# A change to a kernel

A Trainium2 kernel in Tile. Each change is traced through the code before it is run; then its result is given, and at the end why.

## The inputs

From the reference program:

~~~python
D_MODEL = 1024
BATCH = 1
SEQ = 1024
DEPTH = 1
HEAD_DIM = 64
ATTN_GROUPS = ((128, 1), (512, 4), (2048, 16))
ATTN_HEADS_PER_GROUP = 4
ATTN_HEADS = ATTN_HEADS_PER_GROUP * len(ATTN_GROUPS)
ATTN_WIDTH = ATTN_HEADS * HEAD_DIM
BAND_BLOCK = 128
RET_HEADS = 6
RET_QK_DIM = 64
RET_V_DIM = 128
RET_QK_WIDTH = RET_HEADS * RET_QK_DIM
RET_V_WIDTH = RET_HEADS * RET_V_DIM
RET_CHUNK = 128
MEM_LEN = 256
MEM_HEADS = 4
MEM_HEAD_DIM = 128
MEM_WIDTH = MEM_HEADS * MEM_HEAD_DIM
N_BRANCHES = 3
IN_WIDTH = 3 * ATTN_WIDTH + 2 * RET_QK_WIDTH + 2 * RET_V_WIDTH + MEM_WIDTH
D_FF = 2816
CONV_WIDTH = 3
ROPE_THETA = 10000.0
EPS = 1e-6
NEG_INF = -1e30
kernel_name = 'hybrid_dilated_retention_memory_encoder'
_first_inputs = setup_inputs
_narrow_inputs = setup_inputs
~~~

The reference program's inputs, by name, type and shape:

~~~text
x: float32 [1, 1024, 1024]
mem: float32 [1, 256, 1024]
g_mix: float32 [1, 1024]
w_in: float32 [1, 1024, 5120]
w_mem_kv: float32 [1, 1024, 1024]
g_mem: float32 [1, 1024]
ret_decay_fwd: float32 [1, 6]
ret_decay_bwd: float32 [1, 6]
g_ret: float32 [1, 768]
w_proj_attn: float32 [1, 768, 1024]
w_proj_ret: float32 [1, 768, 1024]
w_proj_mem: float32 [1, 512, 1024]
w_gate: float32 [1, 1024, 3072]
b_gate: float32 [1, 3072]
w_out: float32 [1, 1024, 1024]
g_ffn: float32 [1, 1024]
w_up: float32 [1, 1024, 5632]
conv_w: float32 [1, 3, 5632]
conv_b: float32 [1, 5632]
w_down: float32 [1, 2816, 1024]
g_final: float32 [1024]
~~~

## The kernel

This version passes the check below.

~~~python
from contextlib import ExitStack
import numpy as np
import concourse.bass as bass
import concourse.tile as tile
from concourse import mybir
from concourse.masks import make_identity
from concourse._compat import with_exitstack
F32 = mybir.dt.float32
F32R = mybir.dt.float32r
AF = mybir.ActivationFunctionType
ALU = mybir.AluOpType
AX = mybir.AxisListType
P = 128
D = 1024
S = 1024
KT = D // P
NT = S // P
MEM = 256
DFF = 2816
NEG = -1e30
EPS = 1e-6
AH_W = 768
OFF_QA, OFF_KA, OFF_VA = 0, 768, 1536
OFF_QR, OFF_KR, OFF_VR, OFF_GR, OFF_QM = 2304, 2688, 3072, 3840, 4608
HALF = 512
PAIRS = [(g, s) for s in range(2) for g in range(3)]
def shape_tables():
    f32 = np.float32
    inv = f32(10000.0) ** (-(np.arange(0, 64, 2, dtype=f32) / f32(64)))
    ang = np.arange(S, dtype=f32)[:, None] * inv[None, :].astype(f32)
    cos, sin = np.cos(ang).T.astype(f32), np.sin(ang).T.astype(f32)
    cosT = np.tile(cos, (4, 1))
    sinT = np.concatenate([-sin, sin, -sin, sin], 0)
    i = np.arange(P)[:, None]
    j = np.arange(2 * P)[None, :]
    m = np.zeros((P, 7, P), f32)
    m[:, 0:2] = np.where(np.abs(i + 64 - j) <= 64, 0, NEG).reshape(P, 2, P)
    m[:, 2:4] = np.where(np.abs(i - j) <= 64, 0, NEG).reshape(P, 2, P)
    m[:, 4:6] = np.where(np.abs(i + 128 - j) <= 64, 0, NEG).reshape(P, 2, P)
    m[:, 6] = np.where(i // 64 == j[:, :P] // 64, 0, NEG)
    r = np.zeros((P, 4, P), f32)
    c = np.arange(P)
    r[:, 0] = np.maximum(c[None, :] - c[:, None], 0)
    r[:, 1] = np.maximum(c[:, None] - c[None, :], 0)
    r[:, 2] = (c + 1)[None, :]
    r[:, 3] = (P - c)[None, :]
    z = np.zeros((P, 12), f32)
    z[:, :6] = (P - 1 - c)[:, None]
    z[:, 6:] = c[:, None]
    return {
        "t_rope": np.ascontiguousarray(np.stack([cosT, sinT], 1).astype(f32)),
        "t_mask": m,
        "t_ret": r,
        "t_zeta": z,
    }
def merge(a, b):
    out, i, j = [], 0, 0
    while i < len(a) or j < len(b):
        if j >= len(b) or (i < len(a) and i * len(b) <= j * len(a)):
            out.append(a[i])
            i += 1
        else:
            out.append(b[j])
            j += 1
    return out
def run(steps):
    for s in steps:
        s()
def tile_chunks(w, blocks):
    return np.stack([
        w[r0:r0 + nr, c0:c0 + n].reshape(nr // P, P, n).transpose(1, 0, 2).reshape(P, -1)
        for r0, nr, c0, n in blocks
    ])
def mixer_blocks():
    r = []
    for j in range(3):
        r += [("i", 0, D, OFF_QR + P * j, P), ("i", 0, D, OFF_KR + P * j, P),
              ("i", 0, 512, OFF_VR + 256 * j, 256), ("i", 512, 512, OFF_VR + 256 * j, 256),
              ("i", 0, D, OFF_GR + 256 * j, P), ("i", 0, D, OFF_GR + 256 * j + P, P)]
    for g, s in PAIRS:
        r += [("i", 0, D, o + 256 * g + P * s, P) for o in (OFF_QA, OFF_KA, OFF_VA)]
    r += [("i", 0, D, OFF_QM + P * h, P) for h in range(2)]
    r += [("m", 0, D, P * h, P) for h in range(4)]
    r += [("m", 256 * q, 256, 512, 512) for q in range(4)]
    r += [("i", 0, D, OFF_QM + P * h, P) for h in range(2, 4)]
    return r
def mlp_blocks():
    r = []
    for g in range(DFF // 256 + 1):
        if g < DFF // 256:
            for b in (2 * g, 2 * g + 1):
                r += [("u", 0, D, b * P, P), ("u", 0, D, DFF + b * P, P)]
        if g > 0:
            r += [("d", 256 * (g - 1), 256, 0, 512), ("d", 256 * (g - 1), 256, 512, 512)]
    return r
def col_blocks(w, c0, n):
    return tile_chunks(w, [(0, w.shape[0], c0 + P * i, P) for i in range(n)])
def lay_out(i):
    w_in, kv, up, down = (i[n][0] for n in ("w_in", "w_mem_kv", "w_up", "w_down"))
    pick = {"i": w_in, "m": kv, "u": up, "d": down}
    cols = lambda v: np.asarray(v).reshape(-1, P).T
    f, b = i["ret_decay_fwd"][0], i["ret_decay_bwd"][0]
    top = np.arange(P)[:, None] < 64
    vec = [cols(i["g_mix"]), cols(i["g_mem"]), cols(i["g_ret"]), cols(i["b_gate"]), cols(i["g_ffn"]),
           cols(i["conv_w"][0, 0]), cols(i["conv_w"][0, 1]), cols(i["conv_w"][0, 2]), cols(i["conv_b"]),
           np.broadcast_to(f, (P, 6)), np.broadcast_to(b, (P, 6)), np.where(top, f, b)]
    r = {
        "x": i["x"][0], "mem": i["mem"][0],
        "vec": np.concatenate(vec, 1),
        "w_mix": np.concatenate([tile_chunks(pick[t], [blk]) for t, *blk in mixer_blocks()]),
        "w_gate": col_blocks(i["w_gate"][0], 0, 24),
        "w_pa": col_blocks(i["w_proj_attn"][0], 0, 8),
        "w_pr": col_blocks(i["w_proj_ret"][0], 0, 8),
        "w_pm": col_blocks(i["w_proj_mem"][0], 0, 8),
        "w_out": tile_chunks(i["w_out"][0], [(r0, 512, 256 * c, 256) for c in range(4) for r0 in (0, 512)]),
        "w_mlp": np.concatenate([tile_chunks(pick[t], [blk]) for t, *blk in mlp_blocks()]),
        "g_final": i["g_final"],
    }
    r.update(shape_tables())
    return {n: np.ascontiguousarray(v) for n, v in r.items()}
@with_exitstack
def encoder_block(ctx: ExitStack, tc: tile.TileContext, x, mem, vec, w_mix, w_gate, w_pa, w_pr, w_pm,
                  w_out, w_mlp, g_final, t_rope, t_mask, t_ret, t_zeta, out):
    nc = tc.nc
    PS = bass.MemoryType.PSUM
    out = out[0]
    def pool(name, **kw):
        kw.setdefault("bufs", 1)
        return tc.tile_pool(name=name, reuse_waits="tile", **kw)
    cst = ctx.enter_context(tc.tile_pool(name="cst", bufs=1))
    dram = ctx.enter_context(tc.tile_pool(name="dram", bufs=1, space=bass.MemoryType.DRAM))
    ident = cst.tile([P, P], F32, name="ident")
    make_identity(nc, ident)
    vt = cst.tile([P, 248], F32, name="vec")
    gmix, gmem, gret, bgate, gffn = vt[:, 0:8], vt[:, 8:16], vt[:, 16:22], vt[:, 22:46], vt[:, 46:54]
    cw = [vt[:, 54 + 44 * i:98 + 44 * i] for i in range(3)]
    cb = vt[:, 186:230]
    nhalf = cst.tile([P, 16], F32, name="nhalf")
    nc.gpsimd.memset(nhalf, -0.5)
    yr_d = dram.tile([768, S], F32, name="yr_d")
    ya_d = dram.tile([768, S], F32, name="ya_d")
    def mm3(o, lh, ll, rh, rl, first, last, skip=False):
        kw = dict(skip_group_check=True) if skip else {}
        nc.tensor.matmul(o, lh, rh, start=first, stop=False, **kw)
        nc.tensor.matmul(o, lh, rl, start=False, stop=False, **kw)
        nc.tensor.matmul(o, ll, rh, start=False, stop=last, **kw)
    def hilo(hi, lo, src):
        nc.scalar.copy(hi, src)
        nc.vector.tensor_sub(lo, src, hi.bitcast(F32))
    class WStream:
        def __init__(self, wp, specs, ahead=2, raw_bufs=3, bufs=3):
            self.wp, self.specs, self.raw_bufs, self.bufs = wp, specs, raw_bufs, bufs
            self.raw, self.done = [], []
            self.i, self.ahead = 0, ahead
        def _load(self):
            src, a, b = self.specs[len(self.raw)]
            t = self.wp.tile([P, a, b], F32, name="wraw", tag="wraw", bufs=self.raw_bufs)
            nc.sync.dma_start(t, src)
            self.raw.append(t)
        def _prep(self):
            i = len(self.done)
            while len(self.raw) <= i:
                self._load()
            _, a, b = self.specs[i]
            h = self.wp.tile([P, a, b], F32R, name="wh", tag="wh", bufs=self.bufs)
            l = self.wp.tile([P, a, b], F32R, name="wl", tag="wl", bufs=self.bufs)
            hilo(h, l, self.raw[i])
            self.raw[i] = None
            self.done.append((h, l))
        def preload(self, n):
            while len(self.raw) < n:
                self._load()
        def get(self):
            i = self.i
            self.i += 1
            while len(self.raw) < min(i + 1 + self.ahead, len(self.specs)):
                self._load()
            while len(self.done) < min(i + 2, len(self.specs)):
                self._prep()
            r = self.done[i]
            self.done[i] = None
            return r
    def chunk_spec(w, i, kt):
        return (w[i].rearrange("p (k c) -> p k c", k=kt), kt, w.shape[2] // kt)
    def rstd_of(pl, ssq, n, scale, bufs=2):
        r = pl.tile([P, n], F32, name="rstd", tag="rstd", bufs=bufs)
        nc.vector.tensor_scalar(r, ssq, scale, EPS, op0=ALU.mult, op1=ALU.add)
        nc.gpsimd.tensor_tensor(r, r, nhalf[:, :n], op=ALU.pow)
        return r
    def norm_rows(pl, xt, xs):
        ssq = pl.tile([P, 1], F32, name="ssq", tag="ssq", bufs=2)
        nc.scalar.activation(xs, xt, AF.Square, accum_out=ssq)
        r = rstd_of(pl, ssq, 1, 1.0 / D)
        nc.vector.tensor_scalar(xs, xt, r[:, 0:1], None, op0=ALU.mult)
    def to_T(alloc, rows, gain, k, dsth, dstl, kr=None):
        n = len(rows) * P
        pt = alloc()
        kr = k if kr is None else kr
        for i, r in enumerate(rows):
            nc.tensor.transpose(pt[:, i * P:(i + 1) * P], r[:, kr * P:(kr + 1) * P], ident)
        nc.scalar.activation(dsth, pt[:, :n], AF.Copy, scale=gain[:, k:k + 1])
        nc.vector.scalar_tensor_tensor(dstl, pt[:, :n], gain[:, k:k + 1], dsth.bitcast(F32),
                                       op0=ALU.mult, op1=ALU.subtract)
    specs = [chunk_spec(w_mix, i, nr // P) for i, (_, _, nr, _, _) in enumerate(mixer_blocks())]
    order = [(1, w_pr, 6), (0, w_pa, 6), (2, w_pm, 4)]
    for bi, wp_, kt in order:
        gt = [chunk_spec(w_gate, bi * KT + c, KT) for c in range(KT)]
        pr = [chunk_spec(wp_, c, kt) for c in range(KT)]
        specs += gt + pr if bi == 2 else [q for c in range(KT) for q in (gt[c], pr[c])]
    specs += [chunk_spec(w_out, i, 4) for i in range(8)]
    specs += [chunk_spec(w_mlp, i, nr // P) for i, (_, _, nr, _, _) in enumerate(mlp_blocks())]
    W = WStream(ctx.enter_context(pool("w_p")), specs)
    rn = ExitStack()
    n_p = rn.enter_context(pool("n_p", side="right"))
    nTh = [n_p.tile([P, S], F32R, name=f"nTh{k}", tag="n", bufs=16) for k in range(KT)]
    nTl = [n_p.tile([P, S], F32R, name=f"nTl{k}", tag="n", bufs=16) for k in range(KT)]
    pm = ExitStack()
    psA = pm.enter_context(pool("psA", space=PS))
    def acc():
        return psA.tile([P, HALF], F32, name="acc", tag="acc", bufs=3)
    psb = {}
    def small_ps(tag):
        return lambda: psb["pool"].tile([P, HALF], F32, name="ps" + tag, tag=tag, bufs=psb["bufs"][tag])
    pss, pst, psu, psy = (small_ps(t) for t in "stuy")
    def attn_psum(st, name, **bufs):
        psb["pool"] = st.enter_context(pool("ps_" + name, space=PS))
        psb["bufs"] = bufs
    pairs = PAIRS
    com = pm.enter_context(pool("com"))
    rope = com.tile([P, 2, S], F32, name="rope")
    mask = com.tile([P, 7, P], F32, name="mask")
    rett = com.tile([P, 4, P], F32, name="rett")
    zt = com.tile([P, 12], F32, name="zt")
    bp_s = ExitStack()
    attn_psum(bp_s, "ret", s=2, t=1, u=1, y=1)
    with pool("xin") as xp:
        xt = [xp.tile([P, D], F32, name=f"x{t}", tag="x", bufs=8) for t in range(NT)]
        xs = []
        nc.scalar.dma_start(vt, vec)
        for t in range(NT):
            nc.sync.dma_start(xt[t], x[t * P:(t + 1) * P, :])
            if t == 3:
                W.preload(2)
        nc.scalar.dma_start(rope, t_rope)
        nc.gpsimd.dma_start(mask, t_mask)
        nc.gpsimd.dma_start(rett, t_ret)
        nc.gpsimd.dma_start(zt, t_zeta)
        for t in range(NT):
            b = xp.tile([P, D], F32, name=f"xs{t}", tag="xs", bufs=4)
            norm_rows(com, xt[t], b)
            xs.append(b)
            if t % 4 == 3:
                h = t // 4
                for k in range(KT):
                    to_T(pst, xs, gmix, k, nTh[k][:, h * HALF:(h + 1) * HALF],
                         nTl[k][:, h * HALF:(h + 1) * HALF])
                xs = []
    lg = com.tile([P, 18], F32, name="lg")
    nc.vector.tensor_copy(lg, vt[:, 230:248])
    def sm18(nm):
        return com.tile([P, 18], F32, name=nm)
    na, ee, zz, z2, acc_ = (sm18(f"ls{i}") for i in range(5))
    nc.vector.tensor_scalar(na, lg, -1.0, None, op0=ALU.mult)
    nc.vector.tensor_tensor(na, na, lg, op=ALU.min)
    nc.scalar.activation(ee, na, AF.Exp)
    nc.vector.tensor_scalar(zz, ee, 2.0, None, op0=ALU.add)
    nc.vector.reciprocal(zz, zz)
    nc.vector.tensor_mul(zz, zz, ee)
    nc.vector.tensor_mul(z2, zz, zz)
    nc.vector.memset(acc_, 1.0 / 19)
    for m in range(17, 0, -2):
        nc.vector.tensor_mul(acc_, acc_, z2)
        nc.vector.tensor_scalar(acc_, acc_, 1.0 / m, None, op0=ALU.add)
    nc.vector.tensor_mul(acc_, acc_, zz)
    nc.vector.tensor_scalar(lg, lg, 0.0, None, op0=ALU.min)
    nc.vector.scalar_tensor_tensor(lg, acc_, -2.0, lg, op0=ALU.mult, op1=ALU.add)
    zeta = com.tile([P, 12], F32, name="zeta")
    nc.vector.tensor_mul(zeta, zt, lg[:, 0:12])
    nc.scalar.activation(zeta, zeta, AF.Exp)
    gcd = com.tile([P, 6], F32, name="gcd")
    nc.scalar.activation(gcd, lg[:, 12:18], AF.Exp, scale=float(P))
    def proj_T(evac, rh=None, rl=None):
        rh, rl = rh or nTh, rl or nTl
        box = {}
        def half(h):
            if h == 0:
                box["w"] = W.get()
            wh, wl = box["w"]
            ps = acc()
            kt = wh.shape[1]
            for k in range(kt):
                mm3(ps, wh[:, k], wl[:, k], rh[k][:, h * HALF:(h + 1) * HALF],
                    rl[k][:, h * HALF:(h + 1) * HALF], k == 0, k == kt - 1)
            evac(ps, h)
        return [lambda: half(0), lambda: half(1)]
    def perm_out(t, dil, h):
        L = S // dil
        n = HALF // dil
        return t.rearrange("p (r l) -> p r l", r=dil)[:, :, h * n:(h + 1) * n]
    def perm_in(t, dil):
        return t.rearrange("p (l r) -> p r l", r=dil)
    def rotary(dst, dil=1, scale=None):
        def ev(ps, h):
            c = slice(h * HALF, (h + 1) * HALF)
            sw = com.tile([P, HALF], F32, name="sw", tag="sw", bufs=2)
            t = com.tile([P, HALF], F32, name="rt", tag="rt", bufs=1)
            for q in range(4):
                o = q ^ 1
                nc.scalar.copy(sw[q * 32:(q + 1) * 32], ps[o * 32:(o + 1) * 32])
            if scale is None:
                nc.vector.tensor_mul(t, ps, rope[:, 0, c])
                nc.vector.tensor_mul(sw, sw, rope[:, 1, c])
            else:
                nc.vector.scalar_tensor_tensor(t, ps, scale, rope[:, 0, c], op0=ALU.mult, op1=ALU.mult)
                nc.vector.scalar_tensor_tensor(sw, sw, scale, rope[:, 1, c], op0=ALU.mult, op1=ALU.mult)
            nc.vector.tensor_add(perm_out(dst, dil, h), perm_in(t, dil), perm_in(sw, dil))
        return ev
    def copy_T(dst, dil=1):
        def ev(ps, h):
            nc.scalar.copy(perm_out(dst, dil, h), perm_in(ps, dil))
        return ev
    def qk_tile(tag):
        return com.tile([P, S], F32, name=tag, tag=tag, bufs=2)
    def dense_ret(j, st):
        st["q"], st["k"] = qk_tile("q"), qk_tile("k")
        st["v"] = [com.tile([P, NT, P], F32, name="v0", tag="v", bufs=2),
                   st["pool"].tile([P, NT, P], F32, name="v1", tag="v1", bufs=2)]
        a, b = proj_T(rotary(st["q"])), proj_T(rotary(st["k"], scale=0.125))
        steps = [a[0], b[0], a[1], b[1]]
        box = {}
        def vpart(t2):
            if t2 == 0:
                box["w"] = (W.get(), W.get())
            ps = acc()
            for i in range(2):
                t = 2 * t2 + i
                for k in range(KT):
                    wh, wl = box["w"][k // 4]
                    mm3(ps[:, i * 256:(i + 1) * 256], nTh[k][:, t * P:(t + 1) * P], nTl[k][:, t * P:(t + 1) * P],
                        wh[:, k % 4], wl[:, k % 4], k == 0, k == KT - 1)
            for i in range(2):
                nc.scalar.copy(st["v"][i][:, 2 * t2:2 * t2 + 2, :],
                               ps.rearrange("p (a i b) -> p a i b", a=2, i=2)[:, :, i])
        steps += [lambda t2=t2: vpart(t2) for t2 in range(4)]
        st["g"] = None
        def gev(i):
            def ev(ps, h):
                if st["g"] is None:
                    st["g"] = st["pool"].tile([P, 2, S], F32, name="g", tag="g", bufs=1)
                nc.scalar.copy(st["g"][:, i, h * HALF:(h + 1) * HALF], ps)
            return ev
        steps += proj_T(gev(0)) + proj_T(gev(1))
        return steps
    def attn_ret(j, st, bp):
        loc = {}
        def decays():
            dt = loc["dt"] = bp.tile([P, 2, P], F32, name="dt", tag="dt")
            xi = loc["xi"] = bp.tile([P, 2, 2, P], F32, name="xi", tag="xi")
            for i in range(2):
                h = 2 * j + i
                nc.vector.tensor_scalar(dt[:, i], rett[:, 1], lg[:, 6 + h:7 + h], None, op0=ALU.mult)
                nc.vector.scalar_tensor_tensor(dt[:, i], rett[:, 0], lg[:, h:h + 1], dt[:, i],
                                               op0=ALU.mult, op1=ALU.add)
                for d in range(2):
                    nc.scalar.activation(xi[:, i, d], rett[:, 2 + d], AF.Exp, scale=lg[:, 6 * d + h:6 * d + h + 1])
            nc.scalar.activation(dt, dt, AF.Exp)
            loc["kz"] = bp.tile([P, NT, 2, P], F32, name="kz", tag="kz")
            loc["st"] = [bp.tile([P, NT, P], F32, name="stt", tag="st", bufs=2) for _ in range(2)]
            loc["qx"] = [bp.tile([P, S], F32, name="qx", tag="qx", bufs=2) for _ in range(2)]
            loc["yn"] = bp.tile([P, NT, 2, P], F32, name="yn", tag="yn")
            loc["bn"] = bp.tile([P, 2 * NT, 6], F32, name="bn", tag="bn", bufs=2)
            loc["mv"] = bp.tile([P, 2 * NT, 2], F32, name="mv", tag="mv", bufs=2)
        def knat(b):
            ps = pst()
            for i in range(4):
                n = 4 * b + i
                nc.tensor.transpose(ps[:, i * P:(i + 1) * P], st["k"][:, n * P:(n + 1) * P], ident)
            pv = ps.rearrange("p (n c) -> p n c", n=4)
            for i in range(2):
                for d in range(2):
                    z = zeta[:, 6 * d + 2 * j + i:6 * d + 2 * j + i + 1]
                    o = loc["kz"][:, 4 * b:4 * b + 4, i, d * 64:(d + 1) * 64]
                    src = pv[:, :, i * 64:(i + 1) * 64]
                    if d == 0:
                        nc.scalar.activation(o, src, AF.Copy, scale=z)
                    else:
                        nc.vector.tensor_scalar(o, src, z, None, op0=ALU.mult)
        def kv(i, b):
            s_ = loc["st"][i]
            ps = psu()
            for a in range(4):
                n = 4 * b + a
                nc.tensor.matmul(ps[:, a * P:(a + 1) * P], loc["kz"][:, n, i, :], st["v"][i][:, n],
                                 start=True, stop=True)
            pv = ps.rearrange("p (n c) -> p n c", n=4)
            if b == 0:
                nc.gpsimd.memset(s_[0:64, 0, :], 0.0)
                nc.scalar.copy(s_[0:64, 1:5, :], pv[0:64])
                nc.scalar.copy(s_[64:P, 0:3, :], pv[64:P, 1:4])
            else:
                nc.gpsimd.memset(s_[64:P, 7, :], 0.0)
                nc.scalar.copy(s_[0:64, 5:8, :], pv[0:64, 0:3])
                nc.scalar.copy(s_[64:P, 3:7, :], pv[64:P])
        def scan(i):
            s_ = loc["st"][i]
            c = gcd[:, 2 * j + i:2 * j + i + 1]
            for n in range(2, 8):
                m = 7 - n
                nc.vector.scalar_tensor_tensor(s_[0:64, n], s_[0:64, n - 1], c[0:64], s_[0:64, n],
                                               op0=ALU.mult, op1=ALU.add)
                nc.vector.scalar_tensor_tensor(s_[64:P, m], s_[64:P, m + 1], c[64:P], s_[64:P, m],
                                               op0=ALU.mult, op1=ALU.add)
        def qxi(i, d):
            r = slice(64 * i, 64 * i + 64)
            nc.vector.tensor_tensor(
                loc["qx"][i][64 * d:64 * d + 64].rearrange("p (n c) -> p n c", c=P),
                st["q"][r].rearrange("p (n c) -> p n c", c=P),
                loc["xi"][r, i, d][:, None, :].to_broadcast([64, NT, P]), op=ALU.mult)
        def chunk(i, b):
            r = slice(64 * i, 64 * i + 64)
            ps = pss()
            pv = ps.rearrange("p (n c) -> p n c", n=4)
            for a in range(4):
                c = slice((4 * b + a) * P, (4 * b + a + 1) * P)
                nc.tensor.matmul(pv[:, a], st["k"][r, c], st["q"][r, c], start=True, stop=True)
            pr = bp.tile([P, 4, P], F32, name="pr", tag="pr", bufs=2)
            nc.vector.tensor_tensor(pr, pv, loc["dt"][:, i, None].to_broadcast([P, 4, P]), op=ALU.mult)
            yp = psy()
            yv = yp.rearrange("p (n c) -> p n c", n=4)
            for a in range(4):
                n = 4 * b + a
                nc.tensor.matmul(yv[:, a], pr[:, a], st["v"][i][:, n], start=True, stop=False)
                nc.tensor.matmul(yv[:, a], loc["qx"][i][:, n * P:(n + 1) * P], loc["st"][i][:, n, :],
                                 start=False, stop=True)
            yn = loc["yn"]
            nc.scalar.copy(yn[:, 4 * b:4 * b + 4, i], yv)
            for a in range(4):
                n = 4 * b + a
                q = 2 * n + i
                nc.vector.bn_stats(loc["bn"][:, q], yn[:, n, i])
                nc.vector.bn_aggr(loc["mv"][:, q], loc["bn"][:, q])
        def finish0():
            loc["r"] = rstd_of(bp, loc["mv"][:, :, 1], 2 * NT, 1.0)
            nc.scalar.activation(st["g"], st["g"], AF.Silu)
        def finish(b):
            yn = loc["yn"]
            pt = [pst(), pst()]
            for a in range(4):
                n = 4 * b + a
                for i in range(2):
                    q = 2 * n + i
                    nc.vector.tensor_scalar(yn[:, n, i], yn[:, n, i], loc["mv"][:, q, 0:1], loc["r"][:, q:q + 1],
                                            op0=ALU.subtract, op1=ALU.mult)
                    nc.tensor.transpose(pt[i][:, a * P:(a + 1) * P], yn[:, n, i], ident)
            for i in range(2):
                h = 2 * j + i
                o = bp.tile([P, HALF], F32, name="yo", tag="yo", bufs=2)
                nc.vector.scalar_tensor_tensor(o, pt[i], gret[:, h:h + 1], st["g"][:, i, b * HALF:(b + 1) * HALF],
                                               op0=ALU.mult, op1=ALU.mult)
                nc.gpsimd.dma_start(yr_d[h * P:(h + 1) * P, b * HALF:(b + 1) * HALF], o)
        steps = [decays, lambda: knat(0), lambda: knat(1)]
        for i in range(2):
            steps += [lambda i=i: kv(i, 0), lambda i=i: kv(i, 1), lambda i=i: scan(i)]
            steps += [lambda i=i: (qxi(i, 0), qxi(i, 1))]
        steps += [lambda i=i, b=b: chunk(i, b) for b in range(2) for i in range(2)]
        steps += [finish0]
        return steps, [lambda: None, lambda: finish(0), lambda: finish(1)]
    DIL = (1, 4, 16)
    def dense_attn(g, s, st):
        st["q"], st["k"] = qk_tile("q"), qk_tile("k")
        st["v"] = com.tile([P, S], F32, name="va", tag="v", bufs=2)
        return (proj_T(rotary(st["q"], DIL[g])) + proj_T(rotary(st["k"], DIL[g]))
                + proj_T(copy_T(st["v"], DIL[g])))
    def tiles_of(g):
        r = []
        for t in range(8):
            if g == 0:
                k0 = min(max(128 * t - 64, 0), S - 256)
                m = 2 if t == 0 else (4 if t == 7 else 0)
                r.append((128 * t, k0, 2, m))
            elif g == 1:
                r.append((128 * t, 256 * (t // 2), 2, 2 + 2 * (t % 2)))
            else:
                r.append((128 * t, 128 * t, 1, 6))
        return r
    def attn_dil(g, s, st, ap_, stats):
        loc = {}
        til = tiles_of(g)
        starts = sorted({t[1] + P * i for t in til for i in range(t[2])})
        vslot = {c: i for i, c in enumerate(starts)}
        dil = DIL[g]
        def begin():
            loc["V"] = ap_.tile([P, 11, P], F32, name="V", tag="V")
            loc["U"] = ap_.tile([P, S], F32, name="U", tag="U", bufs=4)
            loc["nm"] = ap_.tile([P, 2, 8], F32, name="nm", tag="nm", bufs=6)
            loc["l"] = ap_.tile([P, 2, 8], F32, name="l", tag="l", bufs=6)
        def vnat(b):
            ps = pst()
            cs = starts[4 * b:4 * b + 4]
            for i, c in enumerate(cs):
                nc.tensor.transpose(ps[:, i * P:(i + 1) * P], st["v"][:, c:c + P], ident)
            n = len(cs)
            nc.scalar.copy(loc["V"][:, 4 * b:4 * b + n], ps[:, :n * P].rearrange("p (a b) -> p a b", a=n))
        def tile_s(u_):
            tp, i = divmod(u_, 2)
            w = til[0][2] * P
            nk = til[0][2]
            ps = pss()
            sm = ap_.tile([P, 2, w], F32, name="sm", tag="sm", bufs=3)
            nm, l = loc["nm"], loc["l"]
            r = slice(64 * i, 64 * i + 64)
            for a in range(2):
                q0, k0, _, _ = til[2 * tp + a]
                nc.tensor.matmul(ps[:, a * w:(a + 1) * w], st["q"][r, q0:q0 + P], st["k"][r, k0:k0 + w],
                                 start=True, stop=True)
            for a in range(2):
                t = 2 * tp + a
                mi = til[t][3]
                mk = mask[:, mi:mi + nk].rearrange("p a b -> p (a b)")
                nc.vector.tensor_tensor_reduce(out=sm[:, a], in0=ps[:, a * w:(a + 1) * w], in1=mk, scale=-0.125,
                                               scalar=3e38, op0=ALU.add, op1=ALU.min,
                                               accum_out=nm[:, i, t:t + 1])
            for a in range(2):
                t = 2 * tp + a
                nc.scalar.activation(sm[:, a], sm[:, a], AF.Exp, bias=nm[:, i, t:t + 1], scale=-1.0,
                                     accum_out=l[:, i, t:t + 1])
            rl = ap_.tile([P, 2], F32, name="rl", tag="rl", bufs=3)
            nc.vector.reciprocal(rl, l[:, i, 2 * tp:2 * tp + 2])
            for a in range(2):
                nc.vector.tensor_scalar(sm[:, a], sm[:, a], rl[:, a:a + 1], None, op0=ALU.mult)
            loc[u_] = sm
        def tile_o(u_):
            tp, i = divmod(u_, 2)
            nk = til[0][2]
            sm = loc.pop(u_)
            ps = pst()
            pv = ps[:, :2 * nk * P].rearrange("p (k t q) -> p k t q", t=2, k=nk)
            for a in range(2):
                for k in range(nk):
                    nc.tensor.transpose(pv[:, k, a], sm[:, a, k * P:(k + 1) * P], ident)
            pt = ap_.tile([P, nk, 2, P], F32, name="pt_s", tag="pt_s", bufs=2)
            (nc.scalar.copy if u_ % 2 else nc.vector.tensor_copy)(pt, pv)
            if u_ % 4 == 0:
                loc["u"] = psu()
            u = loc["u"]
            for a in range(2):
                t = 2 * tp + a
                k0 = til[t][1]
                c = slice((t % 4) * P, (t % 4 + 1) * P)
                for k in range(nk):
                    nc.tensor.matmul(u[64 * i:64 * i + 64, c], loc["V"][:, vslot[k0 + k * P], 64 * i:64 * i + 64],
                                     pt[:, k, a], start=k == 0, stop=k == nk - 1)
            if u_ % 4 == 3:
                b = u_ // 4
                if dil == 1:
                    nc.scalar.copy(loc["U"][:, b * HALF:(b + 1) * HALF], u)
                else:
                    unperm(loc["U"], u, dil, b)
        def tail():
            stats[g] = (loc["U"], loc["nm"], loc["l"])
        def second(t):
            if t >= 0:
                tile_o(t)
            if t + 2 < 8:
                tile_s(t + 2)
        steps = [begin] + [lambda b=b: vnat(b) for b in range((len(starts) + 3) // 4)]
        steps += [lambda t=t: second(t) for t in range(-2, 8)] + [tail]
        return steps
    def unperm(dst, u, dil, b):
        nr = dil // 2
        o = dst.rearrange("p (l r) -> p r l", r=dil)[:, b * nr:(b + 1) * nr, :]
        nc.scalar.copy(o, u.rearrange("p (r l) -> p r l", r=nr))
    def combine(s, stats, ap_):
        loc = {}
        def lse():
            loc["lse"] = ap_.tile([P, 3, 2, 8], F32, name="lse", tag="lse")
            for g in range(3):
                nc.vector.tensor_copy(loc["lse"][:, g], stats[g][2])
            nc.scalar.activation(loc["lse"], loc["lse"], AF.Ln)
            for g in range(3):
                nc.vector.tensor_sub(loc["lse"][:, g], loc["lse"][:, g], stats[g][1])
            loc["L"] = []
        def bcast(g):
            L = ap_.tile([P, S], F32, name="L", tag="L", bufs=3)
            for b in range(2):
                W2 = ap_.tile([P, 4, 2, 64], F32, name="lw", tag="sm", bufs=3)
                nc.vector.tensor_copy(W2, loc["lse"][:, g, :, 4 * b:4 * b + 4].rearrange("p h t -> p t h")
                                      [:, :, :, None].to_broadcast([P, 4, 2, 64]))
                ps = pst()
                for a in range(4):
                    t = 4 * b + a
                    nc.tensor.transpose(ps[:, a * P:(a + 1) * P],
                                        W2[:, a].rearrange("p a b -> p (a b)"), ident)
                if DIL[g] == 1:
                    nc.scalar.copy(L[:, b * HALF:(b + 1) * HALF], ps)
                else:
                    unperm(L, ps, DIL[g], b)
            loc["L"].append(L)
        def comb(h):
            c = slice(h * HALF, (h + 1) * HALF)
            L = [t[:, c] for t in loc["L"]]
            m = ap_.tile([P, HALF], F32, name="cm", tag="sm", bufs=3)
            z = ap_.tile([P, HALF], F32, name="cz", tag="sm", bufs=3)
            nc.vector.tensor_tensor(m, L[0], L[1], op=ALU.max)
            nc.vector.tensor_tensor(m, m, L[2], op=ALU.max)
            for g in range(3):
                nc.vector.tensor_sub(L[g], L[g], m)
                nc.scalar.activation(L[g], L[g], AF.Exp)
            nc.vector.tensor_add(z, L[0], L[1])
            nc.vector.tensor_add(z, z, L[2])
            nc.vector.reciprocal(z, z)
            for g in range(3):
                U = stats[g][0]
                nc.vector.tensor_mul(L[g], L[g], z)
                nc.vector.tensor_mul(U[:, c], U[:, c], L[g])
        def store():
            for g in range(3):
                k = 2 * g + s
                nc.gpsimd.dma_start(ya_d[k * P:(k + 1) * P, :], stats[g][0])
        return [lse] + [lambda g=g: bcast(g) for g in range(3)] + [lambda: comb(0), lambda: comb(1), store]
    def mem_norm(ap_, st):
        rows = []
        for t in range(2):
            a = ap_.tile([P, D], F32, name="ma", tag="L", bufs=3)
            nc.sync.dma_start(a, mem[t * P:(t + 1) * P, :])
            ssq = com.tile([P, 1], F32, name="ssq", tag="ssq", bufs=2)
            junk = com.tile([P, D], mybir.dt.bfloat16, name="junk", tag="rt")
            nc.scalar.activation(junk, a, AF.Square, accum_out=ssq)
            r = rstd_of(com, ssq, 1, 1.0 / D)
            nc.vector.tensor_scalar(a, a, r[:, 0:1], None, op0=ALU.mult)
            rows.append(a)
        st["mh"] = ap_.tile([P, KT, MEM], F32R, name="mh", tag="mh")
        st["ml"] = ap_.tile([P, KT, MEM], F32R, name="ml", tag="ml")
        for k in range(KT):
            to_T(pst, rows, gmem, k, st["mh"][:, k], st["ml"][:, k])
    def mem_kv(st):
        def km(h):
            if h == 0:
                st["km"] = com.tile([P, 4, MEM], F32, name="km", tag="v", bufs=2)
                st["vm"] = com.tile([P, 2, HALF], F32, name="vm", tag="v", bufs=2)
            wh, wl = W.get()
            ps = acc()
            for k in range(KT):
                mm3(ps[:, :MEM], wh[:, k], wl[:, k], st["mh"][:, k], st["ml"][:, k], k == 0, k == KT - 1)
            nc.scalar.copy(st["km"][:, h], ps[:, :MEM])
        def vm(q):
            wh, wl = W.get()
            if q == 0:
                st["vps"] = [acc(), acc()]
            for t in range(2):
                for k in range(2):
                    kk = 2 * q + k
                    mm3(st["vps"][t], st["mh"][:, kk, t * P:(t + 1) * P], st["ml"][:, kk, t * P:(t + 1) * P],
                        wh[:, k], wl[:, k], kk == 0, kk == KT - 1)
                if q == 3:
                    nc.scalar.copy(st["vm"][:, t], st["vps"][t])
        return [lambda h=h: km(h) for h in range(4)], [lambda q=q: vm(q) for q in range(4)]
    def attn_mem(h, st, cp, ym):
        loc = {}
        sc = float(P) ** -0.5
        def tile_s(b):
            ps = pss()
            pv = ps.rearrange("p (t m) -> p t m", t=2)
            for a in range(2):
                t = 2 * b + a
                nc.tensor.matmul(pv[:, a], st["qm"][h][:, t * P:(t + 1) * P], st["km"][:, h], start=True, stop=True)
            mx = cp.tile([P, 2], F32, name="mx", tag="mx", bufs=3)
            l = cp.tile([P, 2], F32, name="lm", tag="lm", bufs=3)
            pr = cp.tile([P, 2, MEM], F32, name="pm", tag="pm", bufs=3)
            nc.vector.tensor_reduce(mx, pv, axis=AX.X, op=ALU.max)
            nc.vector.tensor_scalar(mx, mx, -sc, None, op0=ALU.mult)
            for a in range(2):
                nc.scalar.activation(pr[:, a], pv[:, a], AF.Exp, bias=mx[:, a:a + 1], scale=sc,
                                     accum_out=l[:, a:a + 1])
            nc.vector.reciprocal(l, l)
            for a in range(2):
                nc.vector.tensor_scalar(pr[:, a], pr[:, a], l[:, a:a + 1], None, op0=ALU.mult)
            loc[b] = pr
        def tile_o(b):
            pr = loc.pop(b)
            ps = pst()
            pv = ps.rearrange("p (k t q) -> p k t q", k=2, t=2)
            for a in range(2):
                for k in range(2):
                    nc.tensor.transpose(pv[:, k, a], pr[:, a, k * P:(k + 1) * P], ident)
            pt = cp.tile([P, 2, 2, P], F32, name="ptm", tag="ptm", bufs=3)
            nc.vector.tensor_copy(pt, pv)
            if b % 2 == 0:
                loc["u"] = psu()
            u = loc["u"]
            c = slice((b % 2) * 256, (b % 2 + 1) * 256)
            for k in range(2):
                nc.tensor.matmul(u[:, c], st["vm"][:, k, h * P:(h + 1) * P],
                                 pt[:, k].rearrange("p t q -> p (t q)"), start=k == 0, stop=k == 1)
            if b % 2 == 1:
                nc.scalar.copy(ym[h][:, (b // 2) * HALF:(b // 2 + 1) * HALF], u)
        return ([lambda: tile_s(0), lambda: tile_s(1)]
                + [lambda b=b: (tile_o(b), tile_s(b + 2) if b + 2 < 4 else None) for b in range(4)])
    bp = bp_s.enter_context(pool("ret"))
    rst = [{"pool": bp} for _ in range(3)]
    ast = [dict() for _ in pairs]
    run(dense_ret(0, rst[0]))
    carry = []
    for j in range(3):
        de = dense_ret(j + 1, rst[j + 1]) if j < 2 else dense_attn(*pairs[0], ast[0])
        main, late = attn_ret(j, rst[j], bp)
        run(merge(de, carry + main))
        carry = late
    run(carry)
    bp_s.close()
    ap_s = ExitStack()
    attn_psum(ap_s, "dil", s=2, t=2, u=1)
    ap_ = ap_s.enter_context(pool("dil"))
    stats = {}
    carry = []
    cm_ = {}
    for i, (g, s) in enumerate(pairs):
        at = carry + attn_dil(g, s, ast[i], ap_, stats)
        carry = []
        if i + 1 < len(pairs):
            de = dense_attn(*pairs[i + 1], ast[i + 1])
            if i == 1:
                de = de + [lambda: mem_norm(ap_, cm_)]
        else:
            cm_["qm"] = [qk_tile("qk"[h % 2]) for h in range(4)]
            km_steps, vm_steps = mem_kv(cm_)
            de = []
            for h in range(2):
                de += proj_T(copy_T(cm_["qm"][h]))
            de += km_steps
        run(merge(de, at))
        if g == 2:
            carry = combine(s, dict(stats), ap_)
    run(merge(vm_steps, carry))
    ap_s.close()
    ym_s = ExitStack()
    ym_p = ym_s.enter_context(pool("ym_p", side="right"))
    ym = [ym_p.tile([P, S], F32, name=f"ym{h}", tag="ym", bufs=4) for h in range(4)]
    cp_s = ExitStack()
    attn_psum(cp_s, "crs", s=2, t=2, u=1)
    cp = cp_s.enter_context(pool("crs"))
    for h in range(4):
        de = proj_T(copy_T(cm_["qm"][h + 2])) if h < 2 else []
        run(merge(de, attn_mem(h, cm_, cp, ym)))
    cp_s.close()
    pm.close()
    pg = ExitStack()
    psG = pg.enter_context(pool("psG", space=PS))
    def accg():
        return psG.tile([P, HALF], F32, name="accg", tag="accg", bufs=8)
    mg_p = ctx.enter_context(pool("mg"))
    mg = [mg_p.tile([P, S], F32, name=f"mg{c}", tag="mg", bufs=8) for c in range(KT)]
    gs = ExitStack()
    y_p = gs.enter_context(pool("y_p"))
    def y_tile(tag):
        return y_p.tile([P, S], F32R, name=tag, tag=tag, bufs=6)
    def gemm(w, rh, rl, h):
        wh, wl = w
        kt = wh.shape[1]
        ps = accg()
        c = slice(h * HALF, (h + 1) * HALF)
        for k in range(kt):
            mm3(ps, wh[:, k], wl[:, k], rh[k][:, c], rl[k][:, c], k == 0, k == kt - 1)
        return ps
    def gate_half(w, bi, c, h, sg):
        ps = gemm(w, nTh, nTl, h)
        nc.scalar.activation(sg, ps, AF.Sigmoid, bias=bgate[:, bi * KT + c:bi * KT + c + 1])
    mgh = mgl = None
    for bi, _, kt in order:
        yd = {0: ya_d, 1: yr_d, 2: None}[bi]
        yh, yl = [], []
        for k in range(kt):
            if yd is not None:
                r = W.wp.tile([P, S], F32, name="yraw", tag="wraw", bufs=3)
                nc.sync.dma_start(r, yd[k * P:(k + 1) * P, :])
            else:
                r = ym[k]
            a, b = y_tile("yh"), y_tile("yl")
            hilo(a, b, r)
            yh.append(a)
            yl.append(b)
        sgs = {}
        if bi == 2:
            for c in range(KT):
                w = W.get()
                t = (y_p.tile([P, S], F32, name="sgc", tag="yh" if c < 2 else "yl", bufs=6) if c < 4
                     else ym_p.tile([P, S], F32, name="sgc", tag="ym", bufs=4))
                for h in range(2):
                    gate_half(w, bi, c, h, t[:, h * HALF:(h + 1) * HALF])
                sgs[c] = t
            mgh = [n_p.tile([P, S], F32R, name=f"mgh{k}", tag="n", bufs=16) for k in range(KT)]
            mgl = [n_p.tile([P, S], F32R, name=f"mgl{k}", tag="n", bufs=16) for k in range(KT)]
        for c in range(KT):
            hs = [slice(h * HALF, (h + 1) * HALF) for h in range(2)]
            if bi == 2:
                sg = [sgs[c][:, s] for s in hs]
            else:
                w = W.get()
                sg = []
                for h in range(2):
                    t = y_p.tile([P, HALF], F32, name="sg", tag="sg", bufs=4)
                    gate_half(w, bi, c, h, t)
                    sg.append(t)
            w = W.get()
            for h in range(2):
                ps = gemm(w, yh, yl, h)
                m = mg[c][:, hs[h]]
                if bi == order[0][0]:
                    nc.vector.tensor_mul(m, ps, sg[h])
                else:
                    nc.vector.tensor_mul(sg[h], ps, sg[h])
                    nc.vector.tensor_add(m, m, sg[h])
                if bi == 2:
                    hilo(mgh[c][:, hs[h]], mgl[c][:, hs[h]], m)
    gs.close()
    ym_s.close()
    pg.close()
    po = ExitStack()
    psO = po.enter_context(pool("psO", space=PS))
    n2_p = ctx.enter_context(pool("n2_p"))
    n2h = [n2_p.tile([P, S], F32R, name=f"n2h{k}", tag="n2", bufs=16) for k in range(KT)]
    n2l = [n2_p.tile([P, S], F32R, name=f"n2l{k}", tag="n2", bufs=16) for k in range(KT)]
    h_p = po.enter_context(pool("h_p"))
    ssq = h_p.tile([P, NT, 4], F32, name="ssq")
    h_t = [mg_p.tile([P, D], F32, name=f"h{t}", tag="mg", bufs=8) for t in range(NT)]
    def pto():
        return psO.tile([P, HALF], F32, name="pto", tag="pto", bufs=2)
    for t in range(NT):
        nc.sync.dma_start(h_t[t], x[t * P:(t + 1) * P, :])
    for c in range(4):
        ws = (W.get(), W.get())
        rs = []
        tiles = {}
        def out_part(t, ks):
            if t not in tiles:
                tiles[t] = psO.tile([P, 256], F32, name="pso", tag="pso", bufs=6)
            for k in ks:
                wh, wl = ws[k // 4]
                mm3(tiles[t], mgh[k][:, t * P:(t + 1) * P], mgl[k][:, t * P:(t + 1) * P], wh[:, k % 4], wl[:, k % 4],
                    k == 0, k == KT - 1)
        for t in range(NT):
            if c == 0 and t % 4 == 0:
                for u in range(t, t + 4):
                    out_part(u, range(KT - 2))
            out_part(t, range(KT - 2, KT) if c == 0 else range(KT))
            ps = tiles.pop(t)
            hc = h_t[t][:, 256 * c:256 * (c + 1)]
            nc.vector.tensor_add(hc, hc, ps)
            junk = h_p.tile([P, 256], mybir.dt.bfloat16, name="junk", tag="junk", bufs=2)
            nc.scalar.activation(junk, hc, AF.Square, accum_out=ssq[:, t, c:c + 1])
            if c == 3:
                r = h_p.tile([P, 1], F32, name="hss", tag="hss", bufs=2)
                nc.vector.tensor_reduce(r, ssq[:, t], axis=AX.X, op=ALU.add)
                rs.append(rstd_of(h_p, r, 1, 1.0 / D, bufs=5))
                if t % 4 == 3:
                    s_ = slice((t // 4) * HALF, (t // 4 + 1) * HALF)
                    for q in range(2):
                        rows = []
                        for i in range(4):
                            b = h_p.tile([P, HALF], F32, name="hs", tag="hs", bufs=4)
                            nc.vector.tensor_scalar(b, h_t[t - 3 + i][:, q * HALF:(q + 1) * HALF], rs[i][:, 0:1],
                                                    None, op0=ALU.mult)
                            rows.append(b)
                        for k in range(4 * q, 4 * q + 4):
                            to_T(pto, rows, gffn, k, n2h[k][:, s_], n2l[k][:, s_], k - 4 * q)
                    rs = []
    rn.close()
    po.close()
    psF = ctx.enter_context(pool("psF", space=PS))
    f_p = ctx.enter_context(pool("f_p", side="right"))
    NB = DFF // P
    gfin = f_p.tile([P, D], F32, name="gfin")
    nc.gpsimd.dma_start(gfin, bass.AP(tensor=g_final.tensor, offset=g_final.offset, ap=[[0, P], [1, D]]))
    def up_conv(col):
        w = W.get()
        wh, wl = w
        ps = psF.tile([P, S], F32, name="psup", tag="psup", bufs=3)
        for h in range(2):
            c = slice(h * HALF, (h + 1) * HALF)
            for k in range(KT):
                mm3(ps[:, c], wh[:, k], wl[:, k], n2h[k][:, c], n2l[k][:, c], k == 0, k == KT - 1)
        t = f_p.tile([P, S], F32, name="cv", tag="cv", bufs=4)
        nc.scalar.activation(t, ps, AF.Identity, bias=cb[:, col:col + 1], scale=cw[1][:, col:col + 1])
        nc.vector.scalar_tensor_tensor(t[:, 1:S], ps[:, 0:S - 1], cw[0][:, col:col + 1], t[:, 1:S],
                                       op0=ALU.mult, op1=ALU.add)
        nc.vector.scalar_tensor_tensor(t[:, 0:S - 1], ps[:, 1:S], cw[2][:, col:col + 1], t[:, 0:S - 1],
                                       op0=ALU.mult, op1=ALU.add)
        return t
    def mlp_up(gI):
        r = []
        for i in range(2):
            b = 2 * gI + i
            a = up_conv(b)
            nc.scalar.activation(a, a, AF.Silu)
            bb = up_conv(NB + b)
            nc.vector.tensor_mul(bb, a, bb)
            gh = f_p.tile([P, S], F32R, name="gh", tag="gh", bufs=4)
            gl = f_p.tile([P, S], F32R, name="gl", tag="gl", bufs=4)
            hilo(gh, gl, bb)
            r.append((gh, gl))
        return r
    def mlp_down(g, last):
        ws = (W.get(), W.get())
        for t in range(NT):
            pd = psF.tile([P, S], F32, name="psdl", tag="psup", bufs=3) if last else None
            for h in range(2):
                wh, wl = ws[h]
                c = slice(h * HALF, (h + 1) * HALF)
                ps = pd[:, c] if last else psF.tile([P, HALF], F32, name="psd", tag="psd", bufs=2)
                for k in range(2):
                    mm3(ps, g[k][0][:, t * P:(t + 1) * P], g[k][1][:, t * P:(t + 1) * P], wh[:, k], wl[:, k],
                        k == 0, k == 1)
                if not last:
                    nc.vector.tensor_add(h_t[t][:, c], h_t[t][:, c], ps)
            if last:
                o = f_p.tile([P, D], F32, name="o", tag="cv", bufs=4)
                ssq = f_p.tile([P, 1], F32, name="ssq", tag="ssq", bufs=2)
                nc.vector.tensor_add(h_t[t], h_t[t], pd)
                nc.scalar.activation(o, h_t[t], AF.Square, accum_out=ssq)
                r = rstd_of(f_p, ssq, 1, 1.0 / D)
                nc.vector.scalar_tensor_tensor(o, h_t[t], r[:, 0:1], gfin, op0=ALU.mult, op1=ALU.mult)
                nc.sync.dma_start(out[t * P:(t + 1) * P, :], o)
    prev = None
    for gI in range(NB // 2 + 1):
        cur = mlp_up(gI) if gI < NB // 2 else None
        if prev is not None:
            mlp_down(prev, gI == NB // 2)
        prev = cur
_OUTS = [((1, 1024, 1024), 'float32')]
def kernel(**inputs):
    import numpy as _np
    import concourse.bacc as _bacc
    import concourse.tile as _tile
    from concourse import mybir as _mybir
    from concourse.bass_utils import run_bass_kernel_spmd as _run
    nc = _bacc.Bacc("TRN2", target_bir_lowering=False, num_devices=1)
    arrays, args = {}, []
    for name, a in lay_out({n: _np.asarray(v) for n, v in inputs.items()}).items():
        arrays[f"in_{name}_dram"] = a
        args.append(nc.dram_tensor(f"in_{name}_dram", a.shape, _mybir.dt.from_np(a.dtype), kind="ExternalInput").ap())
    for i, (shape, dtype) in enumerate(_OUTS):
        dt = _mybir.dt.from_np(_np.dtype(dtype))
        args.append(nc.dram_tensor(f"out_{i}_dram", shape, dt, kind="ExternalOutput").ap())
    with _tile.TileContext(nc) as tc:
        encoder_block(tc, *args)
    r = _run(nc, [arrays], core_ids=[0])
    got = tuple(r.results[0][f"out_{i}_dram"] for i in range(len(_OUTS)))
    return got[0]
~~~

## The check

Each version is built for the chip and then run in the instruction-level simulator with its race detector on. The run must end, and the outputs must be finite and agree with the reference within bounds. A version can fail by a data race, a semaphore race, a deadlock, NaN or inf, wrong values, a read of memory that it has not written, or a refusal by the build. The simulator fills memory that was never written with NaN and refuses most reads of bytes that still belong to an earlier tile. Tile gives a tile its slot at its first write; tiles of one tag take their slots in the order in which the code first writes them, while other ready work may be reordered; a deadlock over slots is found when the kernel is built.

## Change 1, to the kernel above

~~~diff
--- before.py
+++ after.py
@@ -123,6 +123,7 @@
                   w_out, w_mlp, g_final, t_rope, t_mask, t_ret, t_zeta, out):
     nc = tc.nc
     PS = bass.MemoryType.PSUM
+    ctx.enter_context(tc.manual_schedule(engines={mybir.EngineType.PE}))
     out = out[0]
     def pool(name, **kw):
         kw.setdefault("bufs", 1)
~~~

### Trace

1. The diff has one hunk. It enters `tc.manual_schedule(engines={mybir.EngineType.PE})` on `ctx` after `PS = ...` and before any pool, so it covers the whole kernel. It alters no tile, shape, index, tag, bank or byte. It concerns only the order of TensorE instructions: matmuls and transposes. ACT, DVE, Pool and the DMA queues are not named.

2. Meaning of the line. The builder's body for `manual_schedule` is not printed. By its name and argument, TensorE is issued in the order the code writes it, and the other engines stay with the scheduler. The passing version lets ready PE work be reordered. The question is therefore whether the code's PE order is feasible with the slot counts: no PE instruction may need a slot whose release depends on a later PE instruction.

3. Weight ring: `wh`/`wl` have 3 slots. `get(i)` prepares through i+1. In `dense_ret`, `a[0], b[0], a[1], b[1]` takes i and i+1 and prepares i+2, so three are live. The next `get` prepares i+3 and needs slot i, last read by `a[1]`, which is earlier in PE order. `vpart` and `mlp_down` also take two and prepare a third. This closes.

4. Output projection: for c = 0, four `pso` tiles are opened with `range(KT - 2)` and each is then finished. Four open out of `bufs=6`; no PE wait points forward.

5. Does `g` fit in code order? `st["pool"].tile([P, 2, S], F32, name="g", tag="g", bufs=1)` has one slot in `bp`, shared by the three `rst` entries. In trip j = 0, `de = dense_ret(1, ...)` has 4 + 4 + 4 = 12 steps, and `main` has 3 + 8 + 4 + 1 = 16. `late` (`finish(0)`, `finish(1)`) is returned separately and becomes `carry`, run only in trip j = 1.

6. By hand, trip j = 0: the last four dense steps are gev(0) h0, gev(0) h1, gev(1) h0 and gev(1) h1. Each fills an `acc` tile, and ACT evacuates it with `nc.scalar.copy(st["g"][:, i, ...], ps)` into g(1). That first write needs the slot of g(0). g(0) is still to be read by `nc.vector.scalar_tensor_tensor(o, pt[i], ..., st["g"][...])` in `finish` of head pair 0, so it is not released. The ACT copies wait.

7. `acc` has `bufs=3`. The first three of those steps fill all three slots. The fourth, gev(1) h1, is emitted before `main[15]` (by `merge`, 11·16 = 176 ≤ 15·12 = 180). Its first matmul needs a slot, so it waits for the copy into g(1), which waits for `finish` of pair 0. That needs `nc.tensor.transpose(pt[i]..., yn[:, n, i], ident)`, which is later on PE. With PE held to code order, those transposes cannot pass the blocked matmul. The cycle is matmul → acc slot → copy → g slot → finish read → transpose → matmul. With reordering, the transposes overtake and free it.

8. Is there an independent case in `finish`? `pt = [pst(), pst()]` with `attn_psum(bp_s, "ret", s=2, t=1, u=1, y=1)` gives one slot for tag `t`. PE writes in the order pt[0] a=0, pt[1] a=0, pt[0] a=1, and so on. The second write is the first write of pt[1]. It needs pt[0] released, which needs pt[0] a = 1, 2, 3 and the DVE read after them. Those transposes sit behind it on PE. This is a second cycle, inside one loop trip, independent of `merge`. Under free order the four pt[0] transposes run first, then the DVE read, then pt[1].

9. Remaining places. In the dilated phase t=2 and u=1: `tile_o` uses one `t` tile per call, and `u` is opened at u_ % 4 == 0 and drained at 3, so it holds. `vps` holds two `acc` of three while `combine` uses only `t`. `accg` and `psup` are evacuated by work whose other operands were written earlier in code. `to_T` fills one tile per call. No further cycle is found there.

10. Data order: the change removes no dependency, and semaphores are still generated, so no race or value change follows. Legality: `EngineType.PE` names TensorE; nothing printed shows a refusal of the call.

11. Weighing: two slot cycles follow from PE code order, first the g/acc one in trip 0, then the single-slot `pt` pair. Both are certain on every schedule that keeps PE order, and slot deadlocks are found when the kernel is built. The remaining doubt is only what the builder does with the call. The forecast is a deadlock at build time.

Verdict before the run: it deadlocks (chance of passing: 4 in 100).

### Result

The version deadlocked.

~~~text
DeadlockException: Deadlock detected!
Tile g_1333 (needed by I-1334, InstTensorCopy from kernel.py::351) is waiting for a slot of tag 'g' (without tag= or offset=, a tile's tag is its name) of pool 'ret' (bufs=1); all of that tag's slots are held by g_751.
Tile wh_1593 (needed by I-1595, InstTensorCopy from kernel.py::149) is waiting for a slot of tag 'wh' (without tag= or offset=, a tile's tag is its name) of pool 'w_p' (bufs=3); all of that tag's slots are held by wh_1304, wh_1438, wh_1529.
Tile wraw_1774 (needed by I-1775, InstDMACopy from kernel.py::159) is waiting for a slot of tag 'wraw' (without tag= or offset=, a tile's tag is its name) of pool 'w_p' (bufs=3); all of that tag's slots are held by wraw_1527, wraw_1591, wraw_1768.
Tile dt_2348 (needed by I-2350, InstTensorScalarPtr from kernel.py::362) is waiting for a slot of tag 'dt' (without tag= or offset=, a tile's tag is its name) of pool 'ret' (bufs=1); all of that tag's slots are held by dt_1655.
Tile acc_1493 (needed by I-1494, InstMatmult from kernel.py::145) is waiting for a slot of tag 'acc' (without tag= or offset=, a tile's tag is its name) of pool 'psA' (bufs=3); all of that tag's slots are held by acc_1308, acc_1360, acc_1442.
Tile stt_2360 (needed by I-2424, InstMemset from kernel.py::398) is waiting for a slot of tag 'st' of pool 'ret' (bufs=2); all of that tag's slots are held by stt_1667, stt_1668.
If the tiles on a line above must be live at the same time, raise bufs= for their tag or give some of them another tag.
  line 945, in kernel: with _tile.TileContext(nc) as tc:
~~~

## Trying a fix

Steps 5 to 7 found the first fault: `g_1333` waits on `g_751` (bufs=1), and `acc_1493` on three unevacuated `acc` tiles. Step 8's single-slot `pt` pair is the same slip, unnamed in the message. The repair needs code-order slot releases; raising `g` costs 8 KiB per partition.

~~~diff
--- before.py
+++ after.py
@@ -446,16 +446,15 @@
         def finish(b):
             yn = loc["yn"]
-            pt = [pst(), pst()]
-            for a in range(4):
-                n = 4 * b + a
-                for i in range(2):
+            for i in range(2):
+                pt = pst()
+                for a in range(4):
+                    n = 4 * b + a
                     q = 2 * n + i
                     nc.vector.tensor_scalar(yn[:, n, i], yn[:, n, i], loc["mv"][:, q, 0:1], loc["r"][:, q:q + 1],
                                             op0=ALU.subtract, op1=ALU.mult)
-                    nc.tensor.transpose(pt[i][:, a * P:(a + 1) * P], yn[:, n, i], ident)
-            for i in range(2):
+                    nc.tensor.transpose(pt[:, a * P:(a + 1) * P], yn[:, n, i], ident)
                 h = 2 * j + i
                 o = bp.tile([P, HALF], F32, name="yo", tag="yo", bufs=2)
-                nc.vector.scalar_tensor_tensor(o, pt[i], gret[:, h:h + 1], st["g"][:, i, b * HALF:(b + 1) * HALF],
+                nc.vector.scalar_tensor_tensor(o, pt, gret[:, h:h + 1], st["g"][:, i, b * HALF:(b + 1) * HALF],
                                                op0=ALU.mult, op1=ALU.mult)
                 nc.gpsimd.dma_start(yr_d[h * P:(h + 1) * P, b * HALF:(b + 1) * HALF], o)
@@ -702,11 +701,8 @@
     ast = [dict() for _ in pairs]
     run(dense_ret(0, rst[0]))
-    carry = []
     for j in range(3):
         de = dense_ret(j + 1, rst[j + 1]) if j < 2 else dense_attn(*pairs[0], ast[0])
         main, late = attn_ret(j, rst[j], bp)
-        run(merge(de, carry + main))
-        carry = late
-    run(carry)
+        run(merge(de[:8], main + late) + de[8:])
     bp_s.close()
     ap_s = ExitStack()
~~~

Each head pair's `finish` now precedes the four steps that write the next `g`, and each `pt` is read before the next is opened. Weight order and all slot counts stay, so no space is added. Recounting the other tags in code order finds each needed slot released earlier, including `wh`, `acc`, `sm`, `U` and `n`. The remaining risk is a missed PE ordering or the scheduler's handling of the manual order; both look small. Chance of passing: 90 in 100.

The patched version passed the check.

The run confirms the two edits together: the build ends and the check passes, in the simulator and not on a chip. The patch cures the fault with PE order still fixed. In code order, the gate projections of pairs 1 and 2 no longer interleave with the previous pair's `main`, and `finish` is no longer carried beside the next pair's steps. Neither hunk was run alone, so the need for the `pt` hunk rests on step 8's reading of the code and not on a run.

## Why change 1 failed

The deciding rule, from the code and the message: a slot is released only after the last use of its tile. With TensorE's order fixed, no TensorE instruction may wait, directly or through another engine, for a slot whose release depends on that instruction or a later TensorE instruction. The earlier passing kernel has the same gate and `finish` lines. Free PE order protected them, since ready transposes could overtake the blocked matmul.

On a chip. The build stops while the instructions are being ordered, so no program exists and nothing reaches a chip.

The trace in hindsight. Steps 5 to 7 decided it, and the message bears them out; the merge count in step 7 holds. Step 2 rested on a builder body that is not printed, and the result supports its reading. Step 8's second cycle is not named by the message and was not run by itself; the patched version removes it together with the first. Step 9's other places found no cycle, and the patched version builds with its PE order still fixed.

To carry over. When a change fixes one engine's order in a Tile kernel, walk that engine's instructions in code order and check, for each slot that an instruction or the work it waits for needs, that the slot's release does not depend on that instruction or a later one of the same engine; `merge` and carried steps must be expanded by count.
